# A change to a kernel

A Trainium2 kernel in Tile. Each change is traced through the code before it is run; then its result is given, and at the end why.

## The inputs

From the reference program:

~~~python
D_MODEL = 1024
BATCH = 1
SEQ = 1024
DEPTH = 2
DEC_BATCH = 8
DEC_SEQ = 8
PAST_LEN = 2048
PAGE_SIZE = 128
N_A_LAYERS = DEPTH // 2
N_B_LAYERS = DEPTH - N_A_LAYERS
POOL_WINDOWS = (2, 4, 8, 16)
N_POOL_GROUPS = len(POOL_WINDOWS)
POOL_GROUP = D_MODEL // N_POOL_GROUPS
POOL_HIST = max(POOL_WINDOWS) - 1
WINDOWS = (128, 512, 2048)
DILATIONS = (1, 4, 16)
N_BRANCH = len(WINDOWS)
HEAD_DIM = 64
N_HEADS = D_MODEL // HEAD_DIM
ATTN_WIDTH = N_HEADS * HEAD_DIM
D_FF = -(-8 * D_MODEL // (3 * 256)) * 256
ROPE_THETA = 10000.0
EPS = 1e-6
kernel_name = "yoco_pool_dilated_swa_step"
F32 = jnp.float32
_drawn_inputs = setup_inputs
def setup_inputs(seed: int = 0) -> dict:
    key = jax.random.key(seed)
    ks = jax.random.split(key, 24)
    def nrm(k, shape, scale=1.0):
        return jax.random.normal(k, shape, F32) * scale
    def gain(k, shape):
        return 1.0 + 0.02 * jax.random.normal(k, shape, F32)
    hist = [min(w, PAST_LEN) for w in WINDOWS]
    return {
        "x_prompt": nrm(ks[0], (BATCH, SEQ, D_MODEL)),
        "x_sample": nrm(ks[1], (DEC_BATCH, DEC_SEQ, D_MODEL)),
        "state_pool": nrm(ks[2], (DEC_BATCH, N_A_LAYERS, POOL_HIST, D_MODEL)),
        "cache_kv_w128": nrm(ks[3], (DEC_BATCH, hist[0], 2, N_HEADS, HEAD_DIM)),
        "cache_kv_w512": nrm(ks[4], (DEC_BATCH, hist[1], 2, N_HEADS, HEAD_DIM)),
        "cache_kv_w2048": nrm(ks[5], (DEC_BATCH, hist[2], 2, N_HEADS, HEAD_DIM)),
        "a_norm": gain(ks[6], (N_A_LAYERS, D_MODEL)),
        "pool_w": nrm(ks[7], (N_A_LAYERS, N_POOL_GROUPS, POOL_GROUP, POOL_GROUP), POOL_GROUP ** -0.5),
        "pool_scale": gain(ks[8], (N_A_LAYERS, D_MODEL)),
        "kv_norm": gain(ks[9], (D_MODEL,)),
        "w_kv": nrm(ks[10], (D_MODEL, 2 * N_BRANCH * ATTN_WIDTH), D_MODEL ** -0.5),
        "k_norm": gain(ks[11], (N_BRANCH, HEAD_DIM)),
        "b_norm": gain(ks[12], (N_B_LAYERS, D_MODEL)),
        "w_q": nrm(ks[13], (N_B_LAYERS, D_MODEL, N_BRANCH * ATTN_WIDTH), D_MODEL ** -0.5),
        "q_norm": gain(ks[14], (N_B_LAYERS, N_BRANCH, HEAD_DIM)),
        "w_o": nrm(ks[15], (N_B_LAYERS, ATTN_WIDTH, D_MODEL), ATTN_WIDTH ** -0.5),
        "ffn_norm": gain(ks[16], (DEPTH, D_MODEL)),
        "w_gate": nrm(ks[17], (DEPTH, D_MODEL, D_FF), D_MODEL ** -0.5),
        "w_up": nrm(ks[18], (DEPTH, D_MODEL, D_FF), D_MODEL ** -0.5),
        "w_down": nrm(ks[19], (DEPTH, D_FF, D_MODEL), D_FF ** -0.5),
    }
def setup_inputs(seed=0):
    import zlib
    import numpy as np
    out = dict(_drawn_inputs(seed))
    spreads = {}
    factors = {'a_norm': 2.751,
     'pool_scale': 3.871,
     'kv_norm': 2.842,
     'k_norm': 3.574,
     'b_norm': 8.0,
     'q_norm': 8.0,
     'ffn_norm': 3.454}
    for name, (base, spread) in spreads.items():
        noise = np.random.default_rng([zlib.crc32(name.encode()), seed]).standard_normal(out[name].shape)
        drawn = base * np.exp(spread * noise) if base else spread * noise
        out[name] = __import__('jax').numpy.asarray(drawn.astype(out[name].dtype))
    for name, factor in factors.items():
        out[name] = (out[name] * factor).astype(out[name].dtype)
    return out
~~~

## The kernel

This version passes the check below. Parts that the changes do not touch are left out, as marked.

~~~python
from contextlib import ExitStack
import numpy as np
import concourse.bass as bass
import concourse.tile as tile
from concourse import mybir
from concourse._compat import with_exitstack
FT = mybir.dt.float32
FR = mybir.dt.float32r
AF = mybir.ActivationFunctionType
OP = mybir.AluOpType
AX = mybir.AxisListType
PSUM = bass.MemoryType.PSUM
DRAM = bass.MemoryType.DRAM
D = 1024
# ... lines 15 to 20 stand in the diff
MIX_PS = {"p": 2, "s": 2, "o": 2, "a": 1, "n": 1}
FFN_PS = {"s": 3, "p": 2, "o": 1, "a": 2}
STR_PS = {"f": 8}
ATT_PS = {"s": 3, "p": 2, "o": 1, "a": 2}
# ... lines 25 to 28 left out
NVAL = NS * 2 * 13
# ... lines 30 to 32 left out
ST = NS * TS
T = SP + ST
# ... lines 35 to 46 left out
NB = T // 4
NPAIR = NFF // 2
AHEAD = 3
TORD = (5, 6, 7, 8, 0, 1, 2, 3, 4)
TILES = [(i * 128, 128) for i in range(8)] + [(SP, ST)]
SCORE_QK = 5
SCORE_V = 13
SOFT_RATE = 30
VALUE_SPAN = 96
def _constants():
    inv = (10000.0 ** (-np.arange(0, HD, 2, dtype=np.float64) / HD)).astype(np.float32)
    pos = np.concatenate([np.arange(SP), PAST + np.tile(np.arange(TS), NS)]).astype(np.float32)
# ... lines 59 to 83 left out
    for g, w in enumerate(POOLW):
        src, dst = np.arange(128)[:, None], np.arange(128)[None, :]
# ... lines 86 to 107 left out
def tile_yoco_step(ctx, tc, I, O):
# ... lines 109 to 112 left out
    const = ctx.enter_context(tc.tile_pool(name="const", bufs=1))
    wpool = ctx.enter_context(tc.tile_pool(name="wpool", bufs=1, side="right", reuse_waits="tile"))
    pstack = ctx.enter_context(ExitStack())
    psum = []
    def psum_shares(shares):
        if psum and psum[1] == shares:
            return
        pstack.close()
        psum[:] = pstack.enter_context(tc.tile_pool(name="psum", bufs=1, space=PSUM, reuse_waits="tile")), shares
    psum_shares(MIX_PS)
    dram = ctx.enter_context(tc.tile_pool(name="scratch", bufs=1, space=DRAM))
    def bank(tag):
        return psum[0].tile([128, 512], FT, name="ps_" + tag, bufs=psum[1][tag])
    def pool(name, side="right"):
        return tc.tile_pool(name=name, bufs=1, side=side, reuse_waits="tile")
    def raw_tile():
        return wpool.tile([128, 1024], FT, name="wraw", bufs=3)
    def split_tile():
        return wpool.tile([128, 1024], FR, name="wsplit", bufs=NSPLIT)
    def wide_tile():
        return wpool.tile([128, 1024], FT, name="wsplit", bufs=NSPLIT)
    caches = (I["cache_kv_w128"], I["cache_kv_w512"], I["cache_kv_w2048"])
    kv_s = (O["kv128_sample"], O["kv512_sample"], O["kv2048_sample"])
    kv_p = (O["kv128_prompt"], O["kv512_prompt"], O["kv2048_prompt"])
    copies = []
    for b in (2, 1, 0):
        for n in range(NS):
            for r in range(0, WIN[b] - TS, 128):
                copies.append((b, n, r, min(128, WIN[b] - TS - r)))
    copies_left = list(copies)
    mark = [None]
    def copy_some(k):
        for _ in range(min(k, len(copies_left))):
            b, n, r, m = copies_left.pop(0)
            row = 2 * D
            c = bulk.dma_start(_raw(kv_s[b], (n * WIN[b] + r) * row, [[row, m], [1, row]]),
                           _raw(caches[b], (n * WIN[b] + r + TS) * row, [[row, m], [1, row]]))
            tc.add_manual_dep(c.ins, mark[0].name, mybir.DependencyInfo(
# ... lines 151 to 166 stand in the diff
        nc.scalar.activation(tmp_a, tmp_m, AF.Sqrt)
        nc.vector.reciprocal(out, tmp_a)
        nc.vector.tensor_mul(tmp_a, out, out)
        nc.vector.scalar_tensor_tensor(tmp_a, tmp_a, -0.5, tmp_m, op0=OP.mult, op1=OP.mult)
        nc.vector.scalar_tensor_tensor(out, tmp_a, 1.5, out, op0=OP.add, op1=OP.mult)
    def split(h, l, x):
        nc.scalar.copy(h, x)
        nc.vector.tensor_sub(l, x, h.bitcast(FT))
    def mm3(out, wh, wl, xh, xl, first, last, **kw):
        nc.tensor.matmul(out, wh, xh, start=first, stop=False, **kw)
        nc.tensor.matmul(out, wh, xl, start=False, stop=False, **kw)
        mark[0] = nc.tensor.matmul(out, wl, xh, start=False, stop=last, **kw).ins
    def blk(a, q):
        return a[:, :, q * NB:(q + 1) * NB]
    def form_tiles(pl, names):
        return {(f, g): [pl.tile([128, 4, NB], FR, name=f"x{f}{c}{g}") for c in "hl"] for f in names for g in range(2)}
    class Norm:
        def __init__(self, base, width):
            self.base, self.width = base, width
            w = wide_tile()
            self.acc = w[:, :width]
            if width > 512:
                w = wide_tile()
# ... lines 190 to 192 left out
        def add(self, k, lo, hi):
            lo, hi = max(lo, self.base), min(hi, self.base + self.width)
            if lo >= hi:
                return
            xk, acc = xall[:, k, lo:hi], self.acc[:, lo - self.base:hi - self.base]
            if k == 0:
                nc.scalar.activation(acc, xk, AF.Square)
                return
            sq = self.sq[k % 2][:, :hi - lo]
# ... lines 202 to 216 stand in the diff
        split(*X["B11", g], quarter(0, g))
        split(*X["B21", g], quarter(1, g))
    def forms_sum(g):
        y11, y12, y21, y22 = quarter(0, g), quarter(0, g + 2), quarter(1, g), quarter(1, g + 2)
        nc.vector.tensor_sub(y12, y22, y12)
        nc.vector.tensor_add(y11, y11, y12)
        nc.gpsimd.tensor_sub(y21, y11, y21)
    def forms_two(X, g, f):
        y11, y12, y21, y22 = quarter(0, g), quarter(0, g + 2), quarter(1, g), quarter(1, g + 2)
        split(*X[f, g], {"T2": y11, "T3": y12, "B22": y22, "T1": y22, "T4": y21}[f])
        if f == "B22":
            nc.vector.tensor_sub(y22, y22, y11)
    def pool_mixer(pm, norms, after):
        xs_in, us, steps = {}, {}, []
        def load(i):
            o, n = TILES[i]
            xs_in[i] = pm.tile([128, D], FT, name="xtok", bufs=2)
            src = I["x_prompt"][0, o:o + n, :] if i < 8 else I["x_sample"].rearrange("n t d -> (n t) d")
            sync.dma_start(xs_in[i][:n], src)
        def halves_of(i, x, n, rs=None):
            h, l = us[i] = [pm.tile([128, D], FR, name=f"u{c}", bufs=3) for c in "hl"]
            if rs is None:
                split(h[:n], l[:n], x[:n])
            else:
                nc.scalar.mul(h[:n], x[:n], rs[:n])
                nc.vector.scalar_tensor_tensor(l[:n], x[:n], rs[:n], h[:n].bitcast(FT), op0=OP.mult, op1=OP.subtract)
        load(0)
        gb = pm.tile([128, D], FT, name="gb")
        sync.dma_start(gb, _raw(I["a_norm"], 0, [[0, 128], [1, D]]))
        load(1)
        band = pm.tile([128, 4, 400], FR, name="band")
        first = pm.tile([128, 4, 128], FR, name="first")
        for z in range(2):
# ... lines 250 to 252 left out
            nc.scalar.copy(b2, r)
# ... lines 254 to 264 left out
        def tile_in(i, gi, go, dh, dl):
            o, n = TILES[i]
            x = xs_in[i]
            ss, ms, a, rs = (pm.tile([128, 1], FT, name=nm, bufs=2) for nm in ("ss", "ms", "a", "rs"))
# ... lines 269 to 321 left out
        def mix(gi, dh, dl):
            go, gn = MIX[gi]
            for k in range(8):
# ... lines 325 to 330 left out
                xk = xall[:, k, go:go + gn]
# ... lines 332 to 335 left out
            dh, dl = (pm.tile([128, 8, 256], FR, name=f"d{c}", bufs=2) for c in "hl")
# ... lines 337 to 344 left out
        for step in steps:
            step()
        sync.dma_start(O["pool_sample"][:, 0, 0:7, :], I["state_pool"][:, 0, 8:15, :])
    UNITS = [(c, nm) for c in range(NPAIR) for nm in "gu"]
# ... lines 349 to 355 left out
    def gate_up(layer, X, open_pool, hd, ncopy, begin, then):
# ... lines 357 to 359 left out
        def load(n):
            c, nm = UNITS[n]
# ... lines 362 to 366 left out
        def load_early(n):
            c, nm = UNITS[n]
# ... lines 369 to 396 left out
        def take(n, b, g, src, other=None, op=None):
            c, nm = UNITS[n]
# ... lines 399 to 432 left out
        def tiles(n):
            c, nm = UNITS[n]
            if nm == "g":
                for b in ("B11", "B12", "B21", "B22"):
                    SG[c, b] = pl.tile([128, 2, NB], FT, name="sg", bufs=8)
            u = U[n, "u2"] = pl.tile([128, 2, NB], FT, name="u", bufs=6)
            return u
        def one(n):
            u = tiles(n)
            pa = [bank("f") for g in range(2)]
            for g in range(2):
                product(pa[g], n, "A11", g, True, True)
                nc.scalar.copy(u[:, g], pa[g][:, :NB])
            for g in range(2):
                product(pa[g], n, "A12", g, False, True)
                take(n, "B11", g, pa[g][:, :NB])
        def rest(n, j, pb):
            f = STEPS[j]
            if f == "S3":
                U[n, "u3"] = pl.tile([128, 2, NB], FT, name="u", bufs=6)
            u2, u3 = U[n, "u2"], U.get((n, "u3"))
            for g in range(2):
                p = pb[g] if f == "S4" else bank("f")
                if f == "S1":
                    pb.append(p)
                product(p, n, f, g, f != "S4", True)
                s = p[:, :NB]
                if f == "S2":
                    nc.vector.tensor_add(u2[:, g], u2[:, g], s)
                elif f == "S3":
                    nc.vector.tensor_add(u3[:, g], u2[:, g], s)
                elif f == "S1":
                    take(n, "B22", g, s, u3[:, g], OP.add)
                elif f == "A22":
                    take(n, "B21", g, s, u3[:, g], OP.subtract)
                else:
                    take(n, "B12", g, s, u2[:, g], OP.add)
        dve = tc.manual_schedule(engines={mybir.EngineType.DVE})
        dve.__enter__()
        first = {}
# ... lines 473 to 485 stand in the diff
            u = tiles(n)
            for g in range(2):
                nc.scalar.copy(u[:, g], first[n, "A11", g][:, :NB])
                take(n, "B11", g, first[n, "A12", g][:, :NB], u[:, g], OP.add)
# ... lines 490 to 494 left out
        for n in range(len(UNITS)):
            pb = []
            for j in range(7):
                prep(n + 1, STEPS[j])
                if j == 0:
                    if n > 1:
                        one(n)
                    if n > 2:
                        copy_some(ncopy)
                    if n == len(UNITS) - 1:
                        then()
                elif j > 1:
                    rest(n, j, pb)
    DOWN = (("A11", "B11"), ("S1", "T1"), ("S2", "T2"), ("S4", "B22"), ("S3", "T3"), ("A12", "B21"), ("A22", "T4"))
    class Down:
        def __init__(self, layer, hp, hd):
            self.row, self.hp, self.hd = layer * DFF * D, hp, hd
# ... lines 512 to 515 left out
        def wraw(self, c, j, mh, n, step):
            t = raw_tile().rearrange("p (z f) -> p z f", z=2)
            sync.dma_start(t[:, :n], _raw(I["w_down"], self.row + (2 * c + j) * 128 * D + mh * 512, [[D, 128], [step, n], [1, 512]]))
            return t
        def two(self, key, c, j, mh):
            if c % 2 == 0:
                self.RW[key] = self.wraw(c, j, mh, min(2, NPAIR - c), 256 * D)
            return self.RW[key][:, c % 2]
        def prep(self, n):
# ... lines 525 to 531 left out
            elif fa == "S1":
                r = self.wraw(c, 0, 1, 2, 128 * D)
                src = SK[c] = self.kp.tile([128, 512], FT, name=f"sk{c}")
                nc.gpsimd.tensor_add(src, r[:, 0], r[:, 1])
            elif fa == "S2":
                src = SK[c]
                nc.gpsimd.tensor_sub(src, src, self.two(s, c, 0, 0))
            elif fa == "S4":
                src = SK[c]
                nc.gpsimd.tensor_sub(src, self.two(s, c, 1, 0), src)
            elif fa == "S3":
# ... lines 543 to 545 left out
            elif fa == "A12":
# ... lines 547 to 549 left out
            t = split_tile()
            self.W[n] = t[:, :512], t[:, 512:]
            split(*self.W[n], src)
            cols = slice(0, 2 * NB) if g is None else slice(g * NB, (g + 1) * NB)
            src = self.hp.tile([128, 2 * NB], FT, name="hraw", bufs=6)[:, cols]
            sync.dma_start(src, self.hd[fb, c][:, cols])
# ... lines 556 to 565 stand in the diff
                if c == 0:
                    for g in gs:
                        for i in range(4):
                            pb[i, g] = bank("f")
                self.prep(n + AHEAD)
                (wh, wl), (xh, xl) = self.W.pop(n), self.H.pop(n)
                for i in range(4):
                    for g in gs:
                        m, t = slice(i * 128, i * 128 + 128), slice(g * NB, (g + 1) * NB)
# ... lines 575 to 580 stand in the diff
                    for g in gs:
                        p, u = pb[i, g][:, :NB], uu[:, 2 * i + g]
                        x11, x12, x21, x22 = (xall[:, i + 4 * z, (g + 2 * t) * NB:(g + 2 * t + 1) * NB]
                                              for z in range(2) for t in range(2))
                        if fa == "A11":
                            nc.scalar.copy(u, p)
                            nc.gpsimd.tensor_add(x11, x11, u)
                        elif fa == "S1":
                            nc.vector.tensor_add(x22, x22, p)
                            nc.vector.tensor_add(x12, x12, p)
                        elif fa == "S2":
                            nc.vector.tensor_add(u, u, p)
                            nc.gpsimd.tensor_add(x12, x12, u)
                        elif fa == "S4":
                            nc.vector.tensor_add(x12, x12, p)
                        elif fa == "S3":
                            nc.vector.tensor_add(u, u, p)
                            nc.gpsimd.tensor_add(x22, x22, u)
                            nc.gpsimd.tensor_add(x21, x21, u)
                        elif fa == "A12":
                            nc.vector.tensor_add(x11, x11, p)
# ... lines 602 to 614 stand in the diff
        order.__enter__()
        psum_shares(STR_PS)
        gp, hp, d = ExitStack(), ExitStack(), []
        def open_pool():
            xr.close()
            return gp.enter_context(pool("g1", side="left"))
        def then():
            xa.close()
            d.append(Down(layer, hp.enter_context(pool("dh")), hd))
# ... lines 624 to 647 stand in the diff
    def spill(name, qs, dst, queue=sync):
        for q in qs:
            dst[q] = dram.tile([128, 8, NB], FT, name=f"{name}{q}")
            queue.dma_start(dst[q], blk(xall, q))
    xa, xb, xr = ExitStack(), ExitStack(), ExitStack()
    X = form_tiles(xa.enter_context(pool("xa")), ("B11", "B21"))
    xall = xr.enter_context(pool("xres")).tile([128, 8, T], FT, name="xall")
    x0, x1 = {}, {}
    norms = [Norm(0, 2 * NB), Norm(2 * NB, 2 * NB)]
    def mixed(gi):
        q = gi - 1
        if q < 0:
            return []
        def sums():
            spill("x0", (q,), x0)
# ... lines 663 to 668 stand in the diff
        return [sums, apply] if q < 3 else [sums]
    with pool("pm", side="left") as pm:
        pool_mixer(pm, norms, mixed)
    X.update(form_tiles(xb.enter_context(pool("xb", side="left")), ("T2", "T3", "B22", "T1", "T4")))
    tok_r = const.tile([128, 9], FT, name="tok_r")
    tok_e = const.tile([128, 9], FT, name="tok_e")
    ystack = ExitStack()
    Y = {}
    def y_tiles(pl, part):
        for i in part:
            Y[i] = [pl.tile([128, 8, TILES[i][1]], FR, name=f"y{c}{i}") for c in "hl"] if i < 8 else \
                pl.tile([128, 8, 2 * ST], FR, name="ys")
# ... lines 681 to 687 stand in the diff
            split(yh, yl, x)
            sq = wide_tile().rearrange("p (k t) -> p k t", k=8)[:, :, :n]
# ... lines 690 to 696 stand in the diff
                n = TILES[i][1]
                nc.tensor.matmul(p[:n, i:i + 1], sas[i][:, :n], ones[:, 0:1], start=True, stop=True)
            c = slice(min(part), max(part) + 1)
            ms = pl.tile([128, 9], FT, name="tms", bufs=1)
# ... lines 701 to 718 stand in the diff
    kvd.append(O["kv2048_prompt"][0].rearrange("s c h d -> s c (h d)"))
    kvn = [dram.tile([ST, 2, D], FT, name=f"kvn{b}") for b in range(3)]
    scstack = ctx.enter_context(ExitStack())
# ... lines 722 to 727 stand in the diff
        sync.dma_start(kt, _raw(caches[b], (n * WIN[b] + r) * row, [[DIL[b] * row, 128], [1, D]]))
# ... lines 729 to 741 stand in the diff
            rope = pl.tile([128, 9, 2, 32], FT, name="rope")
            sync.dma_start(rope, I["c_rope"].rearrange("p (i c d) -> p i c d", i=9, c=2))
            gq = pl.tile([128, 6, 64], FT, name="gq")
            sync.dma_start(gq[:, 0:3].rearrange("p b d -> p (b d)"), _raw(I["q_norm"], 0, [[0, 128], [1, 192]]))
            sync.dma_start(gq[:, 3:6].rearrange("p b d -> p (b d)"), _raw(I["k_norm"], 0, [[0, 128], [1, 192]]))
            nc.vector.tensor_scalar(gq[:, 0:3], gq[:, 0:3], HD ** -0.5, None, op0=OP.mult)
# ... lines 748 to 750 left out
            def load(c):
                kd, b, hf = chunks[c]
                if kd == "q":
                    src, col, g = I["w_q"][0], b * D + hf * 512, G_B
                else:
                    src, col, g = I["w_kv"], (3 * D if kd == "v" else 0) + b * D + hf * 512, G_KV
                W[c] = []
                for k2 in range(4):
# ... lines 759 to 761 left out
                    h, l = (pl.tile([128, 1024], FR, name="px", bufs=4) if k2 == 3 else split_tile() for _ in range(2))
                    for kk in range(2):
# ... lines 764 to 766 left out
                        nc.vector.scalar_tensor_tensor(l[:, s], r[:, s], gg, h[:, s].bitcast(FT),
                                                       op0=OP.mult, op1=OP.subtract)
                    W[c].append((h, l))
                if kd != "v" and hf == 0:
# ... lines 771 to 773 left out
                    for z in range(2):
                        s, s2 = slice(z * 32, z * 32 + 32), slice(32 - z * 32, 64 - z * 32)
                        nc.vector.tensor_mul(cg[:, :, s], rope[:, :, 0], gv[:, None, s].to_broadcast([128, 9, 32]))
                        nc.vector.tensor_mul(sg[:, :, s], rope[:, :, 1], gv[:, None, s2].to_broadcast([128, 9, 32]))
                    nc.vector.tensor_scalar(sg[:, :, 0:32], sg[:, :, 0:32], -1.0, None, op0=OP.mult)
                    tabs[kd, b] = cg, sg
            def unit(c, i):
                kd, b, hf = chunks[c]
                o, n = TILES[i]
                p = bank(ROT[(c * 9 + i) % 8])
                for k in range(8):
                    h, l = W[c][k // 2]
                    s = slice((k % 2) * 512, (k % 2) * 512 + 512)
                    if i < 8:
                        mm3(p, Y[i][0][:, k], Y[i][1][:, k], h[:, s], l[:, s], k == 0, k == 7)
                    else:
                        if k < 7:
                            nc.tensor.matmul(p, ys[:, k], h[:, s], start=k == 0, stop=False)
                        nc.tensor.matmul(p[:n], ys[:, k, :n], l[:, s], start=False, stop=False)
                        if k == 7:
                            mark[0] = nc.tensor.matmul(p, ys[:, k], h[:, s], start=False, stop=True).ins
                if i == 8:
                    low = pl.tile([128, 512], FT, name="low", bufs=1)
                    nc.scalar.copy(low[:n], p[n:])
                    nc.vector.tensor_add(low[:n], low[:n], p[:n])
                    p = low
                ot = pl.tile([128, 512], FT, name="ot", bufs=3)
                if kd == "v":
                    nc.scalar.activation(ot[:n], p[:n], AF.Copy, scale=tok_r[:n, i:i + 1])
                else:
                    cg, sg = tabs[kd, b]
                    sq = pl.tile([128, 64], FT, name="sq", bufs=2)
                    ss = pl.tile([128, 8], FT, name="ss", bufs=4)
                    ms = pl.tile([128, 8], FT, name="ms", bufs=4)
                    a = pl.tile([128, 8], FT, name="a", bufs=4)
                    rs = pl.tile([128, 8], FT, name="rs", bufs=4)
                    for h8 in range(8):
                        nc.scalar.activation(sq[:n], p[:n, h8 * 64:h8 * 64 + 64], AF.Square,
                                             accum_out=ss[:n, h8:h8 + 1])
                    rsqrt(rs[:n], ss[:n], ms[:n], a[:n], 1.0 / HD, tok_e[:n, i:i + 1])
                    xn = pl.tile([128, 8, 64], FT, name="xn", bufs=2)
                    if i in XA:
                        for h8 in range(8):
                            nc.scalar.activation(xn[:n, h8], p[:n, h8 * 64:h8 * 64 + 64], AF.Copy, scale=rs[:n, h8:h8 + 1])
                    else:
                        nc.vector.tensor_mul(xn[:n], p[:n].rearrange("p (h d) -> p h d", d=HD),
                                             rs[:n, :, None].to_broadcast([n, 8, 64]))
                    t2 = pl.tile([128, 8, 64], FT, name="t2", bufs=2)
                    for z in range(2):
                        s, s2 = slice(z * 32, z * 32 + 32), slice(32 - z * 32, 64 - z * 32)
                        nc.vector.tensor_mul(t2[:n, :, s], xn[:n, :, s2], sg[:n, i, None, s].to_broadcast([n, 8, 32]))
                    o3 = ot.rearrange("p (h d) -> p h d", d=HD)
                    nc.vector.tensor_mul(o3[:n], xn[:n], cg[:n, i, None, :].to_broadcast([n, 8, 64]))
# ... lines 827 to 830 left out
                elif i < 8:
# ... lines 832 to 834 left out
            todo = (0 for b in (2, 1) for n in range(NS) for r in range(min(TS, DIL[b])) for _ in sample_scores(kpool, b, n, r))
            share = [0, 0] + [SCORE_V if kd == "v" else SCORE_QK for kd, _, _ in chunks[2:]]
            done = 0
            load(0)
            for c in range(len(chunks)):
                if c + 1 < len(chunks):
# ... lines 841 to 850 stand in the diff
    ystack.close()
    for b in range(3):
        sync.dma_start(kv_s[b][:, WIN[b] - TS:].rearrange("n t c h d -> n t (c h d)"),
                       kvn[b].rearrange("(n t) c e -> n t (c e)", t=TS))
    for b in range(2):
        for z in range(WIN[b] // 128):
            r0 = SP - WIN[b] + z * 128
            sync.dma_start(kv_p[b][0, z * 128:(z + 1) * 128].rearrange("s c h d -> s (c h d)"),
                           kvd[b][r0:r0 + 128].rearrange("s c e -> s (c e)"))
    spool = ctx.enter_context(ExitStack())
    s1 = spool.enter_context(pool("s1", side="left"))
    pt = {b: s1.tile([128, 2, ST, 2, 8], FR, name=f"pt{b}") for b in range(3)}
    ptn = [s1.tile([128, 8, 128], FT, name="ptn0"), s1.tile([64, 8, 128], FT, name="ptn1")]
    oS = s1.tile([128, 8, ST], FT, name="oS")
    def sample_softmax(s2):
        smask = s2.tile([128, 576], FT, name="smask")
        sync.dma_start(smask, I["c_smask"])
        qT = [s2.tile([128, 8, ST], FT, name=f"sqT{b}") for b in range(3)]
        kT = [s2.tile([128, 8, ST], FT, name=f"skT{b}") for b in range(3)]
        for b in range(3):
            for src, dst in ((qd[b][SP:T, :], qT[b]), (kvn[b][:, 0, :], kT[b])):
                x = raw_tile()[:64]
                sync.dma_start(x, src)
                p = bank("a")
                for j in range(8):
                    nc.tensor.transpose(p[:, j * 64:j * 64 + 64], x[:, j * 128:(j + 1) * 128], ident[:64, :64])
                nc.scalar.copy(dst, p.rearrange("p (j t) -> p j t", t=64))
        Z = [s2.tile([128, NS, 2, ST], FT, name=f"Z{z}") for z in range(2)]
# ... lines 879 to 882 left out
        def keys(quarter):
            kc = kcs[quarter] = s2.tile([128, 2, NS, 128], FT, name="kc", bufs=1)
            for n4 in range(2):
                x = raw_tile().rearrange("p (n e) -> p n e", n=4)
                sync.dma_start(x, _raw(caches[0], n4 * 4 * WIN[0] * 2 * D + quarter * 256,
                                       [[2 * D, 128], [WIN[0] * 2 * D, 4], [1, 256]]))
                for n2 in range(2):
                    p = bank("a")
# ... lines 891 to 928 left out
        def turn(j, S):
# ... lines 930 to 932 left out
            for bi, b in enumerate((2, 1, 0)):
                src = p[:, bi * 128:(bi + 1) * 128].rearrange("p (h t) -> p t h", h=2)
                hi, lo = (pt[b][:, j // 4, :, c, j % 4 * 2:j % 4 * 2 + 2] for c in range(2))
# ... lines 936 to 954 left out
    def sample_values(s3):
# ... lines 956 to 986 left out
        for n, hf in [(n, hf) for n in range(NS) for hf in range(2)]:
            acc = bank("a")
# ... lines 989 to 1021 left out
    class Tile:
# ... lines 1023 to 1076 left out
        def back(self, bi):
# ... lines 1078 to 1096 left out
            if bi % nb == nb - 1:
                half = bi // nb
# ... lines 1099 to 1109 left out
    def merge(pl, i, U, ml):
        Us, mls = [U], [ml]
        for b in (1, 2):
# ... lines 1113 to 1116 left out
            Us.append(u)
            mls.append(m)
# ... lines 1119 to 1121 left out
        nc.vector.tensor_tensor(M, mls[0][:, 0], mls[1][:, 0], op=OP.min)
        nc.vector.tensor_tensor(M, M, mls[2][:, 0], op=OP.min)
# ... lines 1124 to 1131 left out
        nc.vector.tensor_mul(w, w, M[:, None, :].to_broadcast([128, 3, H]))
        for z in range(3):
            u3 = Us[z].rearrange("p (h d) -> p h d", d=HD)
            (nc.gpsimd if z in MP else nc.vector).tensor_mul(u3, u3, w[:, z, :, None].to_broadcast([128, H, HD]))
# ... lines 1136 to 1139 left out
    def to_features(i, U=None):
        if U is None:
            U = wide_tile()
            sync.dma_start(U, od[i * 128:(i + 1) * 128])
        for h2 in range(2):
            p = bank("a")
# ... lines 1146 to 1154 stand in the diff
        sync.dma_start(mask, I["c_mask"].rearrange("p (a b) -> p a b", a=3))
        s2stack = ExitStack()
        soft = sample_softmax(s2stack.enter_context(pool("s2", side="left")))
        next(soft)
# ... lines 1159 to 1161 left out
        def prep(z):
            if z < len(order):
                b, i, pv = order[z]
                tiles[z] = Tile(pl, b, i, None if pv is None else tiles[z - 1])
        prep(0)
        seq = []
        for z, (b, i, pv) in enumerate(order):
            seq += [(z, bi) for bi in range(2 if pv is None else 4)]
        tiles[0].front(0)
        values = None
        done = 0
        for k, (z, bi) in enumerate(seq):
# ... lines 1174 to 1182 left out
            if values is None:
                for _ in range(SOFT_RATE):
                    if next(soft, "end") == "end":
                        s2stack.close()
                        values = sample_values(spool.enter_context(pool("s3", side="left")))
# ... lines 1188 to 1190 left out
            elif done < NVAL:
                want = NVAL * (k - first) // (VALUE_SPAN * (len(seq) - 1 - first) // 100)
                while done < min(want, NVAL):
                    next(values)
                    done += 1
            if k == len(seq) - TURN:
                for _ in values:
                    pass
                oSd = dram.tile([128, 8, ST], FT, name="oSd")
# ... lines 1200 to 1213 stand in the diff
    X = form_tiles(xa.enter_context(pool("xa1")), ("B11", "B21"))
    xall = xr.enter_context(pool("xres1")).tile([128, 8, T], FT, name="xall")
    for q in range(4):
# ... lines 1217 to 1232 stand in the diff
                    nq = norms[q] = Norm(q * NB, NB)
                    for k in range(4):
                        nq.add(k, 0, T)
                for m, (h, l) in wo.items():
# ... lines 1237 to 1276 stand in the diff
        "pool_scale", "kv_norm", "w_kv", "k_norm", "b_norm", "w_q", "q_norm", "w_o", "ffn_norm", "w_gate", "w_up",
        "w_down"]
_OUTS = [("y_prompt", (1, SP, D)), ("y_sample", (NS, TS, D)), ("pool_prompt", (1, 1, HIST, D)),
         ("pool_sample", (NS, 1, HIST, D)), ("kv128_prompt", (1, 128, 2, H, HD)), ("kv128_sample", (NS, 128, 2, H, HD)),
         ("kv512_prompt", (1, 512, 2, H, HD)), ("kv512_sample", (NS, 512, 2, H, HD)),
         ("kv2048_prompt", (1, SP, 2, H, HD)), ("kv2048_sample", (NS, 2048, 2, H, HD))]
def kernel(**inputs):
# ... lines 1284 to 1286 left out
    arrays, I, O = {}, {}, {}
    data = {n: np.ascontiguousarray(inputs[n]) for n in _INS}
    data.update(_constants())
    for n, a in data.items():
        arrays["in_" + n] = a
        I[n] = nc.dram_tensor("in_" + n, a.shape, mybir.dt.from_np(a.dtype), kind="ExternalInput").ap()
    for n, shape in _OUTS:
        O[n] = nc.dram_tensor("out_" + n, shape, FT, kind="ExternalOutput").ap()
    with tile.TileContext(nc, schedule_with_timeline_sim=True) as tc:
        tile_yoco_step(tc, I, O)
    r = _run(nc, [arrays], core_ids=[0])
    return tuple(r.results[0]["out_" + n] for n, _ in _OUTS)
~~~

## The check

Each version is built for the chip and then run in the instruction-level simulator with its race detector on. The run must end, and the outputs must be finite and agree with the reference within bounds. A version can fail by a data race, a semaphore race, a deadlock, NaN or inf, wrong values, a read of memory that it has not written, or a refusal by the build. The simulator fills memory that was never written with NaN and refuses most reads of bytes that still belong to an earlier tile. Tile gives a tile its slot at its first write; tiles of one tag take their slots in the order in which the code first writes them, while other ready work may be reordered; a deadlock over slots is found when the kernel is built. The race detector takes semaphore waits and drains, with what follows from them, as order. Queue order serves between TensorE's matmuls and transposes, except in the row-tile case below; on another engine it does not order a compute instruction's write after an earlier compute instruction's read, whatever the distance. It also counts as data races, when nothing orders them, two engines on one PSUM bank and 32-partition quadrant, reads included; two matmuls from different row tiles of one tiling mode into one bank and quadrant; and two Pool instructions in which different Q7 cores both read or both write the same 16 partitions, the cores being counted from each operand's start partition. A wait on an engine's compute instruction covers its earlier compute instructions. Most reads of SBUF or PSUM bytes last written under another tensor's name are refused, padding included.

## Change 1, to the kernel above

~~~diff
--- before.py
+++ after.py
@@ -15,6 +15,7 @@
 SP = 1024
 NS, TS = 8, 8
 LAG = 2
+QORD = (0, 2, 1, 3)
 MP = (1, 2)
 XA = ()
 UP = (1, 2, 3, 4, 5, 6, 7, 8)
@@ -151,16 +152,16 @@
                 mybir.DependencyClass.Sync, mybir.DependencyReason.DATA), reason="pace")
     ident = const.tile([128, 128], FT, name="ident")
     sync.dma_start(ident, I["c_ident"])
-    ones = const.tile([128, 128], FT, name="ones")
+    ones = const.tile([128, 8], FT, name="ones")
     nc.vector.memset(ones, 1.0)
     grow = const.tile([48, 128], FT, name="grow")
     gains = [I["a_norm"][0], I["pool_scale"][0], I["ffn_norm"][0], I["ffn_norm"][1], I["kv_norm"], I["b_norm"][0]]
     for j, a in enumerate(gains):
         sync.dma_start(grow[j * 8:(j + 1) * 8, :], a.rearrange("(k p) -> k p", p=128))
-    gcol = const.tile([128, 56], FT, name="gcol")
+    gcol = const.tile([128, 48], FT, name="gcol")
     p = bank("p")
     nc.tensor.transpose(p[:, :48], grow, ident[:48, :48])
-    nc.vector.tensor_copy(gcol[:, :48], p[:, :48])
+    nc.vector.tensor_copy(gcol, p[:, :48])
     G_A, G_PS, G_F0, G_F1, G_KV, G_B = (gcol[:, 8 * j:8 * j + 8] for j in range(6))
     def rsqrt(out, ss, tmp_m, tmp_a, scale, eps=EPS):
         nc.vector.tensor_scalar(tmp_m, ss, scale, eps, op0=OP.mult, op1=OP.add)
@@ -202,15 +203,27 @@
             nc.scalar.activation(sq, xk, AF.Square)
             nc.gpsimd.tensor_add(acc, acc, sq)
         def sums(self, q, tag):
-            self.p = bank(tag)[:, :NB]
-            nc.tensor.matmul(self.p, ones, self.acc[:, q * NB - self.base:(q + 1) * NB - self.base], start=True, stop=True)
+            acc = self.acc[:, q * NB - self.base:(q + 1) * NB - self.base]
+            self.cols = [(c, min(128, NB - c)) for c in range(0, NB, 128)]
+            p = self.p = bank(tag)
+            for j, (c, m) in enumerate(self.cols):
+                nc.tensor.matmul(p[:m, j:j + 1], acc[:, c:c + m], ones[:, 0:1], start=True, stop=True)
+            ss, ms, a, rs = (const.tile([128, 3], FT, name=nm, bufs=2) for nm in ("nss", "nms", "na", "nrs"))
+            nc.vector.memset(ss, 1.0)
+            nc.vector.tensor_copy(ss[:, 0:2], p[:, 0:2])
+            nc.vector.tensor_copy(ss[:m, 2:3], p[:m, 2:3])
+            rsqrt(rs, ss, ms, a, 1.0 / D)
+            self.rs = rs
+        def spread(self):
+            p = self.p[:, 512 - NB:]
+            for j, (c, m) in enumerate(self.cols):
+                nc.tensor.transpose(p[:, c:c + m], self.rs[:m, j:j + 1].to_broadcast([m, 128]), ident[:m, :m])
+            self.r = wide_tile()[:, :NB]
+            nc.scalar.copy(self.r, p)
         def apply(self, q, gain):
-            w = wide_tile()
-            r, ms, a = (w[:, z * NB:(z + 1) * NB] for z in range(3))
-            rsqrt(r, self.p, ms, a, 1.0 / D)
             for k in range(8):
                 xk = xall[:, k, q * NB:(q + 1) * NB]
-                nc.vector.scalar_tensor_tensor(xk, xk, gain[:, k:k + 1], r, op0=OP.mult, op1=OP.mult)
+                nc.vector.scalar_tensor_tensor(xk, xk, gain[:, k:k + 1], self.r, op0=OP.mult, op1=OP.mult)
     def quarter(kh, q):
         return xall[:, 4 * kh:4 * kh + 4, q * NB:(q + 1) * NB]
     def forms_one(X, g):
@@ -473,13 +486,14 @@
         load_early(0)
         begin[0]()
         load_early(1)
-        begin[1]()
         load(0)
         for n in range(2):
             for f in ("A11", "A12"):
                 for g in range(2):
                     p = first[n, f, g] = bank("f")
                     product(p, n, f, g, True, True)
+            if n == 0:
+                begin[1]()
         begin[2]()
         pl = open_pool()
         for n in range(2):
@@ -556,10 +570,10 @@
             t = self.hp.tile([128, 2, 2 * NB], FR, name="hf", bufs=4)
             self.H[n] = t[:, 0], t[:, 1]
             split(t[:, 0, cols], t[:, 1, cols], src)
-        def run(self, kp, ncopy, after):
+        def run(self, kp, ncopy, after, pace):
             self.kp = kp
             uu = kp.tile([128, 8, NB], FT, name="du")
-            pb = {}
+            pb, steps = {}, []
             for n, (s, c, half) in enumerate(self.jobs):
                 fa, fb = DOWN[s]
                 gs = range(2) if half is None else (half,)
@@ -575,6 +589,8 @@
                         mm3(pb[i, g][:, :NB], wh[:, m], wl[:, m], xh[:, t], xl[:, t], c == 0, c == NPAIR - 1)
                 if c in (3, 7):
                     copy_some(ncopy)
+                if steps and c % pace == pace - 1 and (pace > 1 or half is not None):
+                    steps.pop(0)()
                 if c < NPAIR - 1:
                     continue
                 for i in range(4):
@@ -602,13 +618,14 @@
                         else:
                             nc.vector.tensor_sub(x21, x21, p)
                 if fa == "A12":
-                    after("A12")
+                    steps += after("A12")
                 elif fa == "S3":
-                    after(2)
-                    after(3)
+                    steps += after(2) + after(3)
                 elif fa == "A22":
-                    after(half)
-    def swiglu(layer, X, xa, xr, xs, xb, begin, mid, after):
+                    steps += after(half)
+            for step in steps:
+                step()
+    def swiglu(layer, X, xa, xr, xs, xb, begin, mid, after, pace):
         nonlocal xall
         hd = {(f, c): dram.tile([128, 2 * NB], FT, name=f"h{layer}{f}{c}") for f in MATE.values() for c in range(NPAIR)}
         order = tc.manual_schedule(engines={mybir.EngineType.Pool})
@@ -624,24 +641,29 @@
         gate_up(layer, X, open_pool, hd, 3, begin, then)
         gp.close()
         xb.close()
+        if layer:
+            ystack.close()
         mid()
         xall = xr.enter_context(pool("xd", side="left")).tile([128, 8, T], FT, name="xall")
         with pool("dk", side="left") as kp:
             for q in (0, 2, 1, 3):
                 sync.dma_start(blk(xall, q), xs[q])
-            d[0].run(kp, 1, after)
+            d[0].run(kp, 1, after, pace)
         hp.close()
         order.__exit__(None, None, None)
-    def begin(X, gain, norm):
+    def begin(X, gain, norm, gs):
         def apply():
-            forms_sum(0)
+            norm.spread()
+            if 0 in gs:
+                forms_sum(0)
             norm.apply(3, gain)
         def forms():
-            forms_two(X, 0, "T2")
+            if 0 in gs:
+                forms_two(X, 0, "T2")
             forms_sum(1)
             forms_two(X, 1, "T2")
             for f in ("T3", "B22", "T1", "T4"):
-                for g in range(2):
+                for g in gs:
                     forms_two(X, g, f)
         return lambda: norm.sums(3, "f"), apply, forms
     xall = None
@@ -663,6 +685,7 @@
             if q < 3:
                 norms[q // 2].sums(q, "n")
         def apply():
+            norms[q // 2].spread()
             norms[q // 2].apply(q, G_F0)
             if q < 2:
                 forms_one(X, q)
@@ -681,7 +704,7 @@
         return pl
     def split_stream(pl, part):
         sas = {}
-        for i in part:
+        def one(i):
             o, n = TILES[i]
             x = xall[:, :, o:o + n]
             yh, yl = Y[i] if i < 8 else (Y[i][:, :, :ST], Y[i][:, :, ST:])
@@ -690,7 +713,7 @@
             sas[i] = pl.tile([128, 128], FT, name="tsa", bufs=len(part))
             nc.scalar.activation(sq, x, AF.Square)
             nc.vector.tensor_reduce(sas[i][:, :n], sq.rearrange("p k t -> p t k"), axis=AX.X, op=OP.add)
-        def sums(tag):
+        def sums(tag="f"):
             p = bank(tag)
             nc.vector.memset(p[:, :9], 1.0)
             for i in part:
@@ -701,18 +724,17 @@
             a = pl.tile([128, 9], FT, name="ta", bufs=1)
             rsqrt(tok_r[:, c], p[:, c], ms[:, c], a[:, c], 1.0 / D)
             nc.vector.tensor_scalar(tok_e[:, c], ms[:, c], EPS, None, op0=OP.mult)
-        return sums
+        return [lambda i=i: one(i) for i in part] + [sums]
     yp = []
     def mid0():
-        yp.append(y_tiles(ystack.enter_context(pool("y1", side="left")), TORD[:4]))
+        y1 = ystack.enter_context(pool("y1", side="left"))
+        y1.tile([128, 8], FT, name="ypad")
+        yp.append(y_tiles(y1, TORD[:4]))
     def after0(q):
         if q != "A12":
             spill("x1", (q,), x1, bulk)
-        if q == 3:
-            yp.append(split_stream(yp[0], TORD[:4]))
-        elif q == 0:
-            yp[1]("f")
-    swiglu(0, X, xa, xr, x0, xb, begin(X, G_F0, norms[1]), mid0, after0)
+        return split_stream(yp[0], TORD[:4]) if q == 3 else []
+    swiglu(0, X, xa, xr, x0, xb, begin(X, G_F0, norms[1], (0, 1)), mid0, after0, 3)
     psum_shares(FFN_PS)
     qd = [dram.tile([T, D], FT, name=f"q{b}") for b in range(3)]
     kvd = [dram.tile([SP, 2, D], FT, name=f"kv{b}") for b in range(2)]
@@ -722,6 +744,8 @@
     scpool = scstack.enter_context(pool("scpool"))
     sc = {b: scpool.tile([128, H, ST], FT, name=f"sc{b}") for b in (2, 1)}
     y2 = y_tiles(ystack.enter_context(pool("y2")), TORD[4:])
+    y2.tile([128, 32], FT, name="ypad")
+    marks = []
     def sample_scores(pl, b, n, r):
         row = 2 * D
         kt = pl.tile([128, D], FT, name="skt", bufs=3)
@@ -729,13 +753,15 @@
         for t in range(r, TS, DIL[b]):
             qb = pl.tile([128, D], FT, name="sqb", bufs=3)
             c = sync.dma_start(qb, qd[b][SP + n * TS + t:SP + n * TS + t + 1, :].to_broadcast([128, D]))
-            tc.add_manual_dep(c.ins, mark[0].name, mybir.DependencyInfo(
+            tc.add_manual_dep(c.ins, marks[-4].name, mybir.DependencyInfo(
                 mybir.DependencyClass.Sync, mybir.DependencyReason.DATA), reason="pace")
             nc.vector.tensor_mul(qb, kt, qb)
             nc.vector.tensor_reduce(sc[b][:, :, n * TS + t], qb.rearrange("p (h d) -> p h d", d=HD), axis=AX.X, op=OP.add)
             yield
     def projections():
         later = split_stream(y2, TORD[4:])
+        for step in later[:-1]:
+            step()
         xr.close()
         ys = Y[8]
         with pool("proj") as pl, pool("keys") as kpool:
@@ -841,10 +867,11 @@
                     load(c + 1)
                 for e, i in enumerate(TORD):
                     unit(c, i)
-                    if c == 0 and e == 2:
-                        later("p")
-                    want = 2 * ST * (sum(share[:c]) * 9 + share[c] * (e + 1)) // (9 * sum(share))
-                    while done < want:
+                    marks.append(mark[0])
+                    if c == 0 and e == 6:
+                        later[-1]("p")
+                    want = 2 * ST * (sum(share[:c]) * 9 + share[c] * (e + 3)) // (9 * sum(share))
+                    while done < min(want, 2 * ST):
                         next(todo)
                         done += 1
     projections()
@@ -1146,9 +1173,9 @@
             for j in range(4):
                 nc.tensor.transpose(p[:, j * 128:(j + 1) * 128], U[:, (h2 * 4 + j) * 128:(h2 * 4 + j + 1) * 128], ident)
             src = p.rearrange("p (j t) -> p j t", j=4)
-            hi = yah[:, h2 * 4:h2 * 4 + 4, i * 128:(i + 1) * 128]
-            nc.scalar.copy(hi, src)
-            nc.vector.tensor_sub(yal[:, h2 * 4:h2 * 4 + 4, i * 128:(i + 1) * 128], src, hi.bitcast(FT))
+            for q in range(i * 128 // NB, (i * 128 + 127) // NB + 1):
+                lo, hi = max(i * 128, q * NB), min(i * 128 + 128, (q + 1) * NB)
+                split(*(ya[q, c][h2][:, :, lo - q * NB:hi - q * NB] for c in "hl"), src[:, :, lo - i * 128:hi - i * 128])
     psum_shares(ATT_PS)
     with pool("att") as pl:
         mask = pl.tile([128, 3, 128], FT, name="amask")
@@ -1200,14 +1227,17 @@
                 store_q.dma_start(oSd, oS)
                 spool.close()
                 ystack = ctx.enter_context(ExitStack())
-                ypool = ystack.enter_context(pool("y2", side="left"))
-                yah, yal = (ypool.tile([128, 8, T], FR, name=f"ya{c}") for c in "hl")
+                ypool = ystack.enter_context(pool("ya", side="left"))
+                slots = [(q, c, kh) for q in QORD for c in "hl" for kh in range(2)]
+                ya = {(q, c): [] for q in range(4) for c in "hl"}
+                for j, (q, c, _) in enumerate(slots):
+                    ya[q, c].append(ypool.tile([128, 4, NB], FR, name=f"yx{j}", bufs=1))
                 for i in range(7):
                     to_features(i)
                 oS2 = wide_tile()[:, :8 * ST].rearrange("p (j t) -> p j t", j=8)
                 sync.dma_start(oS2, oSd)
-                nc.scalar.copy(yah[:, :, SP:], oS2)
-                nc.vector.tensor_sub(yal[:, :, SP:], oS2, yah[:, :, SP:].bitcast(FT))
+                for kh in range(2):
+                    split(*(ya[3, c][kh][:, :, NB - ST:] for c in "hl"), oS2[:, 4 * kh:4 * kh + 4])
         to_features(7, tiles[len(order) - 1].U)
     scstack.close()
     xa, xb, xr = ExitStack(), ExitStack(), ExitStack()
@@ -1217,16 +1247,31 @@
         sync.dma_start(blk(xall, q), x1[q])
     psum_shares(FFN_PS)
     x2, norms = {}, {}
-    with pool("wox", side="left") as wox:
+    X.update(form_tiles(xb.enter_context(pool("xb1", side="left")), ("T4",)))
+    pending = []
+    def slots_of(g):
+        for z, f in enumerate(("T2", "T3", "B22", "T1")):
+            X[f, g] = [ypool.tile([128, 4, NB], FR, name=f"yx{8 * g + 2 * z + y}", bufs=1) for y in range(2)]
+    def ending(q):
+        def apply():
+            norms[q].spread()
+            norms[q].apply(q, G_F1)
+            if q < 2:
+                forms_one(X, q)
+        steps = [lambda: norms[q].sums(q, "s"), apply]
+        if q == 2:
+            steps += [lambda: slots_of(0), lambda: forms_sum(0)] + [lambda f=f: forms_two(X, 0, f) for f in ("T2", "T3", "B22", "T1", "T4")]
+        return steps
+    for qs in (QORD[:2], QORD[2:]):
         for m4 in range(2):
             wo = {}
             for m in range(m4 * 4, m4 * 4 + 4):
                 r = raw_tile()
                 sync.dma_start(r.rearrange("p (k f) -> p k f", k=8),
                                I["w_o"][0, :, m * 128:(m + 1) * 128].rearrange("(k p) f -> p k f", p=128))
-                wo[m] = [wox.tile([128, 1024], FR, name="wx", bufs=4) if m % 4 == 3 else split_tile() for _ in range(2)]
+                wo[m] = split_tile(), split_tile()
                 split(*wo[m], r)
-            for q in range(4):
+            for q in qs:
                 t = slice(q * NB, (q + 1) * NB)
                 copy_some(2)
                 if m4:
@@ -1237,40 +1282,33 @@
                     p = bank(ROT[m])
                     for k in range(8):
                         s = slice(k * 128, k * 128 + 128)
-                        mm3(p[:, :NB], h[:, s], l[:, s], yah[:, k, t], yal[:, k, t], k == 0, k == 7)
+                        mm3(p[:, :NB], h[:, s], l[:, s], ya[q, "h"][k // 4][:, k % 4], ya[q, "l"][k // 4][:, k % 4], k == 0, k == 7)
                     nc.vector.tensor_add(xall[:, m, t], xall[:, m, t], p[:, :NB])
                     if m4:
                         nq.add(m, 0, T)
-                        if q and m == 4:
-                            norms[q - 1].sums(q - 1, "s")
-                            norms[q - 1].apply(q - 1, G_F1)
-                            if q < 3:
-                                forms_one(X, q - 1)
+                    if pending:
+                        pending.pop(0)()
                 if m4:
                     spill("x2", (q,), x2)
-    ystack.close()
-    X.update(form_tiles(xb.enter_context(pool("xb1", side="left")), ("T2", "T3", "B22", "T1", "T4")))
-    def output(part, h2):
-        for i in part:
-            o, n = TILES[i]
-            p = bank("f")
-            for j in range(4):
-                nc.tensor.transpose(p[:n, j * 128:(j + 1) * 128], xall[:, h2 * 4 + j, o:o + n], ident)
-            y = wide_tile()[:, :512]
-            (nc.scalar.copy if i % 2 else nc.vector.tensor_copy)(y[:n], p[:n])
-            dst = O["y_prompt"][0, o:o + n] if i < 8 else O["y_sample"].rearrange("n t d -> (n t) d")
-            sync.dma_start(dst[:, h2 * 512:(h2 + 1) * 512], y[:n])
+                    if q < 3:
+                        pending += ending(q)
+    for step in pending:
+        step()
+    slots_of(1)
+    def output(i, h2):
+        o, n = TILES[i]
+        p = bank("f")
+        for j in range(4):
+            nc.tensor.transpose(p[:n, j * 128:(j + 1) * 128], xall[:, h2 * 4 + j, o:o + n], ident)
+        y = wide_tile()[:, :512]
+        (nc.scalar.copy if i % 2 else nc.vector.tensor_copy)(y[:n], p[:n])
+        dst = O["y_prompt"][0, o:o + n] if i < 8 else O["y_sample"].rearrange("n t d -> (n t) d")
+        sync.dma_start(dst[:, h2 * 512:(h2 + 1) * 512], y[:n])
     def after1(q):
-        if q == 3:
-            output((5, 6, 7, 8), 0)
-            output((5, 6, 7, 8), 1)
-        elif q == "A12":
-            output((0, 1, 2, 3, 4), 0)
-        elif q == 0:
-            output((0, 1), 1)
-        elif q == 1:
-            output((2, 3, 4), 1)
-    swiglu(1, X, xa, xr, x2, xb, begin(X, G_F1, norms[3]), lambda: None, after1)
+        part = {2: [], 3: [(i, h2) for h2 in range(2) for i in (5, 6, 7, 8)], "A12": [(i, 0) for i in range(5)],
+                0: [(i, 1) for i in (0, 1)], 1: [(i, 1) for i in (2, 3, 4)]}[q]
+        return [lambda i=i, h2=h2: output(i, h2) for i, h2 in part]
+    swiglu(1, X, xa, xr, x2, xb, begin(X, G_F1, norms[3], (1,)), lambda: None, after1, 1)
     xr.close()
     copy_some(len(copies_left))
 _INS = ["x_prompt", "x_sample", "state_pool", "cache_kv_w128", "cache_kv_w512", "cache_kv_w2048", "a_norm", "pool_w",
~~~

### Trace

1. Hunks in diff order.
- `QORD = (0, 2, 1, 3)`: new quarter order.
- `ones` shrinks to [128, 8], `gcol` to [128, 48].
- `Norm.sums`: column matmuls into `bank(tag)`, tiles `nss`, `nms`, `na`, `nrs`; new `spread` with transposes into the same bank and a `wide_tile`; `apply` reads `self.r`.
- `gate_up`: `begin[1]()` moves between the n=0 and n=1 groups of `bank("f")`.
- `Down.run`: `after` returns steps, popped by `pace`.
- `swiglu`: `ystack.close()` for layer 1; `begin` takes `gs`.
- `mixed.apply` calls `spread`.
- `split_stream` returns steps; `mid0` and `y2` get `ypad`; `after0` is paced.
- `marks[-4]` replaces `mark[0]`.
- `projections`: `later[-1]("p")` moves from e == 2 to e == 6; `want` uses e + 3.
- `to_features` writes per-quarter tiles `ya[q, c][kh]`, tags `yx0` to `yx15`.
- Output projection: loop over `QORD` halves, `pending`, `slots_of`, `wo` all from `split_tile`.
- `output` and `after1` become steps.

2. Shapes. T = 1024 + 64 = 1088, NB = 272. `cols` = (0,128), (128,128), (256,16). After the loop `m` = 16. The matmuls write `p[:128,0]`, `p[:128,1]`, `p[:16,2]`. The copies read `p[:, 0:2]` and `p[:16, 2:3]`, exactly those elements. Rows 16 to 127 of `ss[:, 2]` come from `memset(ss, 1.0)`, so `rsqrt` sees finite written data. The printed uses of `ones` are now `ones[:, 0:1]`, and the `gcol` slices end at column 48.

3. `spread`. It writes columns 240 to 511 of the bank, away from columns 0 to 2. Each transpose takes an [m, 128] broadcast of `rs[:m, j]` and gives [128, m] with element (p, t) = rs of token c + t. The three pieces fill all 272 columns before `nc.scalar.copy(self.r, p)`. The transposes read `rs`, which follows the VectorE copies out of the bank, so TensorE and VectorE are apart in time. Nothing accumulates. The operand has free step 0; the Trainium skill does not say whether TensorE accepts that, so a refusal here is an open risk and not a finding.

4. `bank("f")` count in the opening, 8 slots. Order of first writes: `sums(3)` takes slot 1, n=0 takes 2 to 5, `begin[1]` runs `spread` and `apply`, n=1 takes four more. That is nine tiles. Does the ninth wait for ever? It needs the sums bank, whose last reader is `nc.scalar.copy(self.r, p)`. The transposes before that copy are written ahead of the n=1 products and depend only on `rs`. The slot frees, so no cycle forms. The n=0 products read forms `B11` and `B21`, which `forms_one` made for g = 0, 1 earlier.

5. Pacing in layer 0, pace 3. `after0(3)` returns four `one` steps and `sums`. D_FF = 2816, 22 blocks, NPAIR = 11. Pops occur at c = 2, 5, 8: three in the A12 job, two in the first A22 job. Tiles 5 to 8 cover columns 640 to 1087, inside quarters 2 and 3 (544 to 1087). Are these final? After S3, A12 writes `x11` and A22 writes `x21`, both with t = 0, quarters 0 and 1. Quarters 2 and 3 are untouched. The `sums` step takes a `bank("f")` in the middle of an A22 job: `after(half)` shows A22 runs by halves, four banks live, so a free slot exists. Construction of `self.jobs` is left out.

6. `tok_r` and `tok_e` for tiles 0 to 4. TORD = (5,6,7,8,0,1,2,3,4). The writers are in `sums`:
`rsqrt(tok_r[:, c], p[:, c], ms[:, c], a[:, c], 1.0 / D)` and `nc.vector.tensor_scalar(tok_e[:, c], ms[:, c], EPS, ...)`, with `c = slice(min(part), max(part) + 1)`. The first part writes columns 5 to 8 in step 5. The second part writes columns 0 to 4, only when `later[-1]("p")` runs.
The readers are in `unit(c, i)`: `scale=tok_r[:n, i:i + 1]` for kind "v", `tok_e[:n, i:i + 1]` in `rsqrt` otherwise. Either kind reads column i.
Chunk c = 0 by hand:
- e=0 to 3: i = 5, 6, 7, 8, columns written.
- e=4: i = 0, reads column 0. `c == 0 and e == 6` is false so far.
- e=5: i = 1, reads column 1, unwritten.
- e=6: `unit(0, 2)` runs first and reads column 2; `later[-1]("p")` follows it.
- e=7, 8: i = 3, 4, columns written.
Before the change the call sat at e == 2, ahead of e = 4. Is there another writer? `tok_r` and `tok_e` are allocated by `const.tile([128, 9], ...)` in printed consecutive lines with no memset; `nc.vector.memset(p[:, :9], 1.0)` covers the PSUM bank only. `later[:-1]` holds only the `one` steps, which write `Y`, `sq` and `sas`. Tile takes dependencies from trace order, so the later write waits for these reads. Three units read columns 0, 1, 2 before any write, on every schedule.

7. How step 6 shows. The tiles have their slots, given at the write of columns 5 to 8, so the build has no slot fault. Columns 0 to 2 were never written under that name. The stated rule refuses a read of bytes last written under another tensor's name. Whether the `const` bytes were used earlier cannot be fixed from the printed lines. If the read passes, the value is likely NaN, for tokens 0 to 383 of chunk 0. The first event in both cases is the read of unwritten memory.

8. `marks[-4]`. `share` starts [0, 0], so `want` is 0 for c = 0, 1 and `marks` holds 19 entries at the first use. The dependency points to an earlier matmul. The cap 2·ST = 128 equals the yields: 2 branches × 8 × 8. The data order of `qb` on `qd[b]` rests on the `chunks` order, which is left out.

9. `ya` tiles. Tile i=2 spans 256 to 383: q=0 takes 256 to 271, q=1 takes 272 to 383. Tile 7 spans 896 to 1023, in q=3, local columns 80 to 207; `NB - ST` = 208 starts the sample part. Slots: q0 is `yx0`-`yx3`, q2 `yx4`-`yx7`, q1 `yx8`-`yx11`, q3 `yx12`-`yx15`. `slots_of(0)` reuses `yx0`-`yx7`, whose readers all lie in the first `qs`; the form writes are popped during the second. `slots_of(1)` tiles are written in `begin[2]`, after all projection matmuls. No cycle there.

10. `pending`. After the first half it holds 2 + 9 steps; the second half offers 16 pops. `apply(q)` follows `spill("x2", (q,))`. `forms_sum(0)` needs quarters 0 and 2 normalised and `forms_one(X, 0)` done, all earlier in the list. `wo` holds 8 `wsplit` tiles at once, with `Norm` and `spread` tiles beside them; NSPLIT is left out, so a slot deadlock cannot be shown.

11. Pacing in layer 1, pace 1: pops happen only when `half is not None`, with four banks free. Outputs (i, 0) for tiles 0 to 4 read rows k 0 to 3, final after A12; (0,1), (1,1) read columns below 272, final after half 0.

12. Weighing. Build-time risks (zero-step TensorE operand, `wsplit` slots, pool space and close order) would come first but are open risks and not findings. The fault in step 6 is certain: `unit(0, 0)` reads `tok_e` or `tok_r` column 0 before its writer. The forecast is failure by a read of unwritten memory, with NaN as the second possibility.

Verdict before the run: it reads memory that it has not written, or goes out of bounds (chance of passing: 4 in 100).

### Result

The version read memory that it had not written, or went out of bounds.

~~~text
RuntimeError: Attempt to read data for sbuf tensor tok_e_1318 (id: 155) accessed memory that's uninitialized
~~~

## Trying a fix

Step 6 found this: `tok_e_1318` is the `tok_e` whose column 0 `unit(0, 0)` reads at e = 4, while the change's `e == 6` delays its writer. A repair must write columns 0 to 4 before `unit(0, 0)` reads column 0; with the call kept behind `unit(c, i)`, e = 3 is the latest such turn.

~~~diff
--- before.py
+++ after.py
@@ -869,5 +869,5 @@
                     unit(c, i)
                     marks.append(mark[0])
-                    if c == 0 and e == 6:
+                    if c == 0 and e == 3:
                         later[-1]("p")
                     want = 2 * ST * (sum(share[:c]) * 9 + share[c] * (e + 3)) // (9 * sum(share))
~~~

After e = 3 only tiles 5 to 8 have been read, and their columns were written in layer 0. The call then fills columns 0 to 4 of `tok_r` and `tok_e` before tile 0. It takes the same single bank of tag `p`, so a slot cycle is unlikely. The remaining risk is a fault the stop concealed: the `marks[-4]` pacing, the reused `yx` slots or the layer 1 steps. Chance of passing: 84 in 100.

The patched version passed the check.

The run confirms that moving the call to e = 3 closes the fault in the simulator; the patched version was not run on a chip. The patch cures it: columns 0 to 4 are written before tile 0 reads them. It gives up three of the four turns by which the change delayed the call, and keeps one. The worries about `marks[-4]`, the `yx` slots and the layer 1 steps did not show, but no run tested those hunks alone.

## Why change 1 failed

A column of `tok_r` or `tok_e` must be written in trace order before a unit reads it. The rule comes from the code: `c = slice(min(part), max(part) + 1)` fills only the columns of its own part, and Tile takes dependencies in the order in which the code traces the accesses. Before the change, the call at e == 2 stood ahead of the first tile of the second part.

A chip would be harmed too (not run): tokens 0 to 383 of chunk 0 would use stale SBUF bytes as the epsilon of their normalisation.

The trace in hindsight. Step 6 decided it, by running chunk 0 over `TORD` by hand. Step 10 miscounts `pending`: the two steps of `ending(0)` are popped during the `m` loop of q = 2 in the first half, so 9 steps remain after it, not 2 + 9. This does not touch the verdict.

The message settles that chunk 0 reads `tok_e`, so it is not of kind "v", and that the read is refused rather than passed on as NaN (step 7). The patched version keeps the zero-step transpose operand (step 3), the eight `wsplit` tiles of `wo` (step 10) and `marks[-4]` (step 8), so these doubts close for the build and the simulator only. Steps 5 and 11 inferred four live banks from the printed `after(half)` and `half is not None`, while the construction of `self.jobs` is left out; steps 8 and 10 rested on the left-out `chunks` and NSPLIT. The trace named no second fault, and the run showed none.

To carry over. When a deferred step that fills some columns of a shared tile is moved later in a loop, run the loop over its permuted order (here `TORD`) and check that the call still stands before the first unit that reads those columns.
